# A change to a kernel

A Trainium2 kernel in Tile for eight cores. Each change is traced through the code before it is run; then its result is given, and at the end why.

## The inputs

From the reference program:

~~~python
D_MODEL = 2048
BATCH = 1
SEQ = 256
DEPTH = 1
CTX_LEN = 256
GRID_W = 64
Q_BLOCK = 128
ROPE_THETA = 10000.0
EPS = 1e-6
ADA_CHUNKS = 6
A_HEADS = 16
A_KV_HEADS = 4
A_HEAD_DIM = 128
B_HEADS = 8
B_HEAD_DIM = 64
B_V_DIM = 2 * B_HEAD_DIM
A_Q = A_HEADS * A_HEAD_DIM
A_KV = A_KV_HEADS * A_HEAD_DIM
B_QK = B_HEADS * 2 * B_HEAD_DIM
B_V = B_HEADS * B_V_DIM
KV_WIDTH = 2 * A_KV + B_QK + B_V
IN_WIDTH = KV_WIDTH + A_Q + B_QK + 2 * D_MODEL
D_FF = -(-8 * D_MODEL // (3 * 256)) * 256
kernel_name = "hybrid_gqa_diffattn_prefix_dit_block"
_drawn_inputs = setup_float32
def setup_float32(seed: int = 0) -> dict:
    key = jax.random.key(0)
    ks = jax.random.split(key, 24)
    f32 = jnp.float32
    L = DEPTH
    def w(k, shape, fan_in, s=1.0):
        return jax.random.normal(k, shape, f32) * (s * fan_in ** -0.5)
    def gain(k, shape):
        return 1.0 + 0.05 * jax.random.normal(k, shape, f32)
    return {
        'x': jax.random.normal(ks[0], (BATCH, SEQ, D_MODEL), f32),
        'c': jax.random.normal(ks[1], (BATCH, D_MODEL), f32),
        'ctx': jax.random.normal(ks[2], (BATCH, CTX_LEN, D_MODEL), f32),
        'c_ctx': jax.random.normal(ks[3], (D_MODEL,), f32),
        'w_ada': w(ks[4], (L, D_MODEL, ADA_CHUNKS * D_MODEL), D_MODEL, 0.5),
        'b_ada': 0.02 * jax.random.normal(ks[5], (L, ADA_CHUNKS * D_MODEL), f32),
        'norm1_g': gain(ks[6], (L, D_MODEL)),
        'w_in': w(ks[7], (L, D_MODEL, IN_WIDTH), D_MODEL),
        'q_norm_a': gain(ks[8], (L, A_HEAD_DIM)),
        'k_norm_a': gain(ks[9], (L, A_HEAD_DIM)),
        'q_norm_b': gain(ks[10], (L, B_HEAD_DIM)),
        'k_norm_b': gain(ks[11], (L, B_HEAD_DIM)),
        'lam_q1': 0.1 * jax.random.normal(ks[12], (L, B_HEAD_DIM), f32),
        'lam_k1': 0.1 * jax.random.normal(ks[13], (L, B_HEAD_DIM), f32),
        'lam_q2': 0.1 * jax.random.normal(ks[14], (L, B_HEAD_DIM), f32),
        'lam_k2': 0.1 * jax.random.normal(ks[15], (L, B_HEAD_DIM), f32),
        'subln_g': gain(ks[16], (L, B_V_DIM)),
        'w_br_a': w(ks[17], (L, A_Q, D_MODEL), A_Q),
        'w_br_b': w(ks[18], (L, B_V, D_MODEL), B_V),
        'w_out': w(ks[19], (L, D_MODEL, D_MODEL), D_MODEL),
        'norm2_g': gain(ks[20], (L, D_MODEL)),
        'w_ff_gate': w(ks[21], (L, D_MODEL, D_FF), D_MODEL),
        'w_ff_up': w(ks[22], (L, D_MODEL, D_FF), D_MODEL),
        'w_ff_down': w(ks[23], (L, D_FF, D_MODEL), D_FF),
    }
def setup_float32(seed=0):
    import zlib
    import numpy as np
    out = dict(_drawn_inputs(seed))
    spreads = {}
    factors = {'norm1_g': 8.0,
     'q_norm_a': 8.0,
     'k_norm_a': 8.0,
     'q_norm_b': 8.0,
     'k_norm_b': 8.0,
     'lam_q1': 8.0,
     'lam_k1': 4.166,
     'lam_q2': 64.0,
     'lam_k2': 8.0,
     'subln_g': 7.505,
     'norm2_g': 3.681}
    for name, (base, spread) in spreads.items():
        noise = np.random.default_rng([zlib.crc32(name.encode()), seed]).standard_normal(out[name].shape)
        drawn = base * np.exp(spread * noise) if base else spread * noise
        out[name] = __import__('jax').numpy.asarray(drawn.astype(out[name].dtype))
    for name, factor in factors.items():
        out[name] = (out[name] * factor).astype(out[name].dtype)
    return out
def setup_inputs():
    return {k: jnp.asarray(v).astype(jnp.bfloat16) for k, v in setup_float32(0).items()}
~~~

## The kernel

This version passes the check below. Parts that the changes do not touch are left out, as marked.

~~~python
import math
import numpy as np
import ml_dtypes
import concourse.bass as bass
from concourse import mybir
BF = mybir.dt.bfloat16
F32 = mybir.dt.float32
F16 = mybir.dt.float16
AF = mybir.ActivationFunctionType
ALU = mybir.AluOpType
AX = mybir.AxisListType
C8 = ("core_a", "core_b", "hbm")
EPS = 1e-6
GROUPS = [list(range(8))]
# ... lines 15 to 20 stand in the diff
        "w_ff_gate": (None, None, C8),
        "w_ff_up": (None, None, C8),
        "w_ff_down": (None, C8, None),
    }
def _rope_tables():
    def ang(hd):
        nf = hd // 4
        freqs = (10000.0 ** (-np.arange(nf, dtype=np.float32) / nf)).astype(np.float32)
        row = np.repeat(np.arange(4, dtype=np.float32), 64)
        col = np.tile(np.arange(64, dtype=np.float32), 4)
        return np.concatenate([row[:, None] * freqs, col[:, None] * freqs], axis=-1)
# ... lines 32 to 35 left out
    return np.ascontiguousarray(t.reshape(2, 128, 384).transpose(1, 0, 2))
def kernel(tc, ins, outs):
    nc = tc.nc
    V, A, P, T, S = nc.vector, nc.scalar, nc.gpsimd, nc.tensor, nc.sync
    SYNC = mybir.DependencyInfo(mybir.DependencyClass.Sync, mybir.DependencyReason.DATA)
    hist = []
    def wd(dst, src):
        d = S.dma_start(out=dst, in_=src)
        if len(hist) >= LIMIT:
            tc.add_manual_dep(d.ins, hist[-LIMIT].ins.name, SYNC, reason="bound the loads in flight")
        hist.append(d)
# ... lines 47 to 55 stand in the diff
            return psp.tile([128, 512], F32, tag="b", name=name)
        def bankb(name="pbb"):
            return psp.tile([128, 1024], BF, tag="b", name=name)
# ... lines 59 to 90 stand in the diff
            wada = ins["w_ada"][0].rearrange("(k p) c -> p k c", p=128)
            def load_ada(ch, step=4):
                w = slot()[:, 0:4096].rearrange("p (k c) -> p k c", k=16)
                for k in range(0, 16, step):
# ... lines 95 to 146 stand in the diff
                for j in range(2):
                    pm = bank()
# ... lines 149 to 193 stand in the diff
                    V.tensor_tensor(out=TA[:, rt, 0, i, :], in0=rope[:, rt, 0:128], in1=gq[:, o:o + 128], op=ALU.mult)
                    V.tensor_tensor(out=TA[:, rt, 1, i, 0:64], in0=rope[:, rt, 192:256], in1=gq[:, o + 64:o + 128], op=ALU.mult)
                    V.tensor_tensor(out=TA[:, rt, 1, i, 64:128], in0=rope[:, rt, 256:320], in1=gq[:, o:o + 64], op=ALU.mult)
                for i, o in ((0, 320), (1, 256)):
                    V.tensor_tensor(out=TB[:, rt, 0, i, :], in0=rope[:, rt, 128:192], in1=gq[:, o:o + 64], op=ALU.mult)
                    V.tensor_tensor(out=TB[:, rt, 1, i, 0:32], in0=rope[:, rt, 320:352], in1=gq[:, o + 32:o + 64], op=ALU.mult)
                    V.tensor_tensor(out=TB[:, rt, 1, i, 32:64], in0=rope[:, rt, 352:384], in1=gq[:, o:o + 32], op=ALU.mult)
            lp = cst.tile([128, 2, 64], F32, name="lp")
            V.tensor_tensor(out=lp[:], in0=lamv[:, 0:4:2, :], in1=lamv[:, 1:4:2, :], op=ALU.mult)
            ls = cst.tile([128, 2], F32, name="ls")
# ... lines 204 to 211 left out
            pB = [bank() for _ in range(2)]
            for k in range(16):
                w = wi[k // 4][:, k % 4, :]
                for rt in range(2):
                    lh = hT[:, k, 128 * rt:128 * rt + 128]
                    T.matmul(pA[rt][:, 0:384], lh, w[:, 0:384], start=(k == 0), stop=(k == 15))
                    T.matmul(pB[rt][:], lh, w[:, 384:896], start=(k == 0), stop=(k == 15))
            qk = cst.tile([128, 2, 5, 128], F16, name="qk")
            kc = cst.tile([128, 2, 2, 128], F16, name="kc")
            vv = cst.tile([128, 4, 2, 128], BF, name="vv")
# ... lines 222 to 228 stand in the diff
                ms = tmp.tile([128, 7], F32, tag="ms", name="ms")
                V.reduce_sum(ms[:, 0:3], sq[:, 0:384].rearrange("p (u d) -> p u d", u=3), axis=AX.X)
                V.reduce_sum(ms[:, 3:7], sq[:, 384:640].rearrange("p (u d) -> p u d", u=4), axis=AX.X)
# ... lines 232 to 245 stand in the diff
                V.tensor_tensor(out=t1a[:, 2, :], in0=xa[:, 2, :], in1=TA[:, rt, 0, 1, :], op=ALU.mult)
                for h in range(2):
                    lo, hi = 64 * h, 64 * h + 64
                    so, sh = 64 - 64 * h, 128 - 64 * h
                    P.tensor_tensor(out=t2a[:, 0:2, lo:hi], in0=xa[:, 0:2, so:sh], in1=TA[:, rt, 1, 0:1, lo:hi].to_broadcast([128, 2, 64]), op=ALU.mult)
                    P.tensor_tensor(out=t2a[:, 2, lo:hi], in0=xa[:, 2, so:sh], in1=TA[:, rt, 1, 1, lo:hi], op=ALU.mult)
                V.tensor_tensor(out=qk[:, rt, 0:3, :], in0=t1a, in1=t2a, op=ALU.add)
                x4 = xb.rearrange("p (u s) d -> p u s d", u=2)
                t1b = t1[:, 384:640].rearrange("p (u s d) -> p u s d", u=2, s=2)
                t2b = t2[:, 384:640].rearrange("p (u s d) -> p u s d", u=2, s=2)
                V.tensor_tensor(out=t1b, in0=x4, in1=TB[:, rt, 0, :, :].unsqueeze(2).to_broadcast([128, 2, 2, 64]), op=ALU.mult)
                for h in range(2):
                    lo, hi = 32 * h, 32 * h + 32
# ... lines 259 to 278 stand in the diff
                ms = tmp.tile([128, 3], F32, tag="msc", name="msc")
                V.reduce_sum(ms[:, 0:1], sq[:, 0:128], axis=AX.X)
                V.reduce_sum(ms[:, 1:3], sq[:, 128:256].rearrange("p (u d) -> p u d", u=2), axis=AX.X)
                V.tensor_scalar(out=ms[:], in0=ms[:], scalar1=EPS, scalar2=None, op0=ALU.add)
                rr = tmp.tile([128, 3], F32, tag="rrc", name="rrc")
                P.tensor_tensor(out=rr[:], in0=ms[:], in1=mhalf[:, 0:3], op=ALU.pow)
                V.scalar_tensor_tensor(out=kc[:, rt, 0, :], in0=pC[rt][:, 0:128], scalar=rr[:, 0:1], in1=gq[:, 128:256], op0=ALU.mult, op1=ALU.mult)
                for s in range(2):
# ... lines 287 to 293 stand in the diff
                    T.transpose(pk[:, i * 512 + rt * 128:i * 512 + rt * 128 + 128], kc[:, rt, i, :], identh[:])
                    T.transpose(pk[:, i * 512 + 256 + rt * 128:i * 512 + 384 + rt * 128], qk[:, rt, u, :], identh[:])
            V.tensor_copy(kT[:].rearrange("p a b -> p (a b)"), pk[:])
            pq = bankh()
# ... lines 298 to 314 stand in the diff
                V.tensor_scalar(out=nb[:], in0=nm[:], scalar1=scale, scalar2=None, op0=ALU.mult)
                pr = tmp.tile([128, 512], BF, tag="pr", bufs=4, name="pr")
                sm = tmp.tile([128, 1], F32, tag="sm", bufs=8, name="sm")
                A.activation(pr[:], ps[:], AF.Exp, bias=nb[:], scale=scale, accum_out=sm[:])
                rc = tmp.tile([128, 1], F32, tag="rc", bufs=8, name="rc")
                V.reciprocal(rc[:], sm[:])
                return pr, rc
            def attend(pair, vidx):
                pt = bankb("pT")
                for i, (pr, rc) in enumerate(pair):
# ... lines 325 to 335 left out
            for qt in range(2):
# ... lines 337 to 341 left out
                V.tensor_scalar(out=o0[:], in0=po[:, 0:128], scalar1=pair[0][1][:], scalar2=None, op0=ALU.mult)
                o1 = tmp.tile([128, 128], F32, tag="o1", name="o1")
                V.scalar_tensor_tensor(out=o1[:], in0=po[:, 128:256], scalar=nl[:], in1=o0[:], op0=ALU.mult, op1=ALU.add)
                so = tmp.tile([128, 1], F32, tag="so", name="so")
                oj = tmp.tile([128, 128], F32, tag="oj", name="oj")
                A.activation(oj[:], o1[:], AF.Square, scale=128 ** -0.5, accum_out=so[:])
                V.tensor_scalar(out=so[:], in0=so[:], scalar1=EPS, scalar2=None, op0=ALU.add)
                ro = tmp.tile([128, 1], F32, tag="ro", name="ro")
                P.tensor_tensor(out=ro[:], in0=so[:], in1=mhalf[:, 0:1], op=ALU.pow)
                ob = tmp.tile([128, 128], BF, tag="ob", name="ob")
# ... lines 352 to 358 stand in the diff
                po = attend(pair, 0)
                for i in range(2):
                    oa = tmp.tile([128, 128], BF, tag="oa", name="oa")
# ... lines 362 to 382 stand in the diff
            V.tensor_copy(gm[:, 1, :], ad[:, 3, :, 0])
            dg = cst.tile([128, 2, 128], BF, name="dg")
            for j in range(2):
                P.tensor_scalar(out=dg[:, j, :], in0=ident[:], scalar1=gm[:, 1, j:j + 1], scalar2=None, op0=ALU.mult)
            A2 = cst.tile([128, 8, 2], F32, name="A2")
            V.scalar_tensor_tensor(out=A2[:], in0=g2[:, :, 1, :], scalar=1.0, in1=n2g.rearrange("p (r j) -> p r j", r=8), op0=ALU.add, op1=ALU.mult)
            xs = hbuf[:, 0:4128].rearrange("p (k n) -> p k n", k=16)
            V.tensor_copy(xs[:, :, 256].rearrange("p (r j) -> p r j", r=8), g2[:, :, 0, :])
            pxo = bankb()
            for j in range(2):
# ... lines 393 to 396 left out
            wbb = slot()[:, 0:2048].rearrange("p (k c) -> p k c", k=8)
            for k in range(0, 8, 4):
                wd(wbb[:, k:k + 4, :], ins["w_br_b"][0].rearrange("(k p) c -> p k c", p=128)[:, k:k + 4, :])
            wba = slot()[:, 0:4096].rearrange("p (k c) -> p k c", k=16)
            for k in range(0, 16, 4):
                wd(wba[:, k:k + 4, :], ins["w_br_a"][0].rearrange("(k p) c -> p k c", p=128)[:, k:k + 4, :])
            wot = slot()[:, 0:4096].rearrange("p (k c) -> p k c", k=16)
            for k in range(0, 16, 4):
                wd(wot[:, k:k + 4, :], ins["w_out"][0].rearrange("(k p) c -> p k c", p=128)[:, k:k + 4, :])
            mg = cst.tile([128, 2, 256], BF, name="mg")
# ... lines 407 to 419 stand in the diff
                bcast(bufB[:, j, :, :], mg[:, j, :])
            xn_ = cst.tile([128, 2, 256], BF, name="xnew")
            pw = [bank("pw") for _ in range(2)]
            for jj in range(2):
# ... lines 424 to 430 stand in the diff
                bcast(bx[:, j, :, :], xn_[:, j, :])
                A.activation(sq2[:, j, :], xn_[:, j, :], AF.Square, scale=2048 ** -0.5)
            pss = bank("pss")
            for t in range(2):
                for j in range(2):
                    T.matmul(pss[:, t:t + 1], sq2[:, j, 128 * t:128 * t + 128], ones[:, 0:1], start=(j == 0), stop=(j == 1))
            ssl = cst.tile([128, 2], F32, name="ssl")
            V.tensor_copy(ssl[:], pss[:, 0:2])
            bcast(gss[:], ssl[:])
            ss2 = cst.tile([128, 2], F32, name="ss2")
            V.reduce_sum(ss2[:], gss[:].rearrange("p r t -> p t r"), axis=AX.X)
            V.tensor_scalar(out=ss2[:], in0=ss2[:], scalar1=EPS, scalar2=None, op0=ALU.add)
            rs2 = cst.tile([128, 2], F32, name="rs2")
            P.tensor_tensor(out=rs2[:], in0=ss2[:], in1=mhalf[:, 0:2], op=ALU.pow)
# ... lines 445 to 465 stand in the diff
                    if r % 2 == 0:
# ... lines 467 to 507 stand in the diff
                for s in range(0, 8):
# ... lines 509 to 516 stand in the diff
                        A.copy(pT[:, j, s, :], pd[:, 0:256])
                bcast(bufB[:, j, :, :], pT[:, j, :, :], pat="R p S f -> S p R f", form="rearrange")
            fin = cst.tile([128, 2, 256], BF, name="fin")
            bo = bufA[:].rearrange("p r a b -> p (r a b)")[:, 0:4096].rearrange("p (t r b) -> p t r b", t=2, r=8)
            pf = [bank("pf") for _ in range(2)]
            for t in range(2):
                for j in range(2):
                    o = pf[t][:, 128 * j:128 * j + 128]
                    T.matmul(o, xn_[:, j, 128 * t:128 * t + 128], ident[:], start=True, stop=False)
                    for r in range(8):
# ... lines 527 to 533 left out
~~~

## The check

Each version is built for the chip and then run in the instruction-level simulator with its race detector on. The run must end, and the outputs must be finite and agree with the reference within bounds. A version can fail by a data race, a semaphore race, a deadlock, NaN or inf, wrong values, a read of memory that it has not written, or a refusal by the build. The simulator fills memory that was never written with NaN and refuses most reads of bytes that still belong to an earlier tile. Tile gives a tile its slot at its first write; tiles of one tag take their slots in the order in which the code first writes them, while other ready work may be reordered; a deadlock over slots is found when the kernel is built.

## Change 1, to the kernel above

~~~diff
--- before.py
+++ after.py
@@ -15,6 +15,7 @@
 LIMIT = 4
 def input_shard_spec():
     return {
+        "ctx": (None, C8, None),
         "w_br_a": (None, None, C8),
         "w_br_b": (None, None, C8),
         "w_out": (None, None, C8),
@@ -47,9 +48,10 @@
         return d
     ident_d = nc.inline_tensor(np.eye(128, dtype=np.float32).astype(ml_dtypes.bfloat16), "ident_const")
     identh_d = nc.inline_tensor(np.eye(128, dtype=np.float16), "identh_const")
+    grp_d = nc.inline_tensor(np.kron(np.eye(32, dtype=np.float32), np.ones((4, 4), dtype=np.float32)), "grp_const")
     rope_d = nc.inline_tensor(_rope_tables(), "rope_const")
     with tc.sbuf_pool(name="cst", bufs=1) as cst, \
-         tc.sbuf_pool(name="ring", bufs=9) as ring, \
+         tc.sbuf_pool(name="ring", bufs=12) as ring, \
          tc.sbuf_pool(name="tmp", bufs=2) as tmp, \
          tc.psum_pool(name="ps", bufs=8) as psp:
         def bank(name="pb"):
@@ -59,32 +61,50 @@
         def bankh(name="pbh"):
             return psp.tile([128, 1024], F16, tag="b", name=name)
         def slot():
-            return ring.tile([128, 5632], BF, tag="w", name="w")
+            return ring.tile([128, 4224], BF, tag="w", name="w")
         g1 = cst.tile([128, 8, 2, 2, 2], F32, name="g1")
         g2 = cst.tile([128, 8, 2, 2], F32, name="g2")
         gss = cst.tile([128, 8, 2], F32, name="gss")
-        bufA = cst.tile([128, 8, 3, 256], BF, name="bufA")
+        bufA = cst.tile([128, 8, 2, 256], BF, name="bufA")
+        bufO = cst.tile([128, 8, 256], BF, name="bufO")
         bufB = cst.tile([128, 2, 8, 256], BF, name="bufB")
-        with tc.collective(replica_groups=GROUPS, shared_outs=[g1[:], g2[:], gss[:], bufA[:], bufB[:]], sems=13) as cc:
+        hbuf = cst.tile([128, 8224], BF, name="hbuf")
+        hT = hbuf[:, 0:4096].bitcast(F16).rearrange("p (k n) -> p k n", k=16)
+        hcT = hbuf[:, 4096:8192].bitcast(F16).rearrange("p (k n) -> p k n", k=16)
+        cg = bufA[:].rearrange("p j r n -> p (j r n)")[:, 0:4096].bitcast(F16).rearrange("p (r k n) -> p r k n", r=8, k=16)
+        xg = bufB[:].rearrange("p j r n -> p (j r n)").bitcast(F16).rearrange("p (r k n) -> p r k n", r=8, k=16)
+        with tc.collective(replica_groups=GROUPS, shared_outs=[g1[:], g2[:], gss[:], bufA[:], bufB[:], bufO[:]], sems=15) as cc:
             sem = list(cc.sems)
-            def bcast(dst, src, pat="R p f -> S p R f", form="repeat"):
+            def send(dst, src, pat="R p f -> S p R f", form="repeat"):
                 s = sem.pop(0)
                 inc = cc.remote_dma_broadcast_einops(dst, src, remote_sem=s, **{form: pat})
-                cc.wait_inc(s, inc, acquire=[dst])
-            xsl = slot()
-            xt = [xsl[:, 2048 * t:2048 * t + 2048] for t in range(2)]
+                return lambda **k: cc.wait_inc(s, inc, acquire=[dst], **k)
+            def bcast(*a, block=False, **k):
+                send(*a, **k)(block_collective=block)
             sv = cst.tile([128, 128], BF, name="sv")
+            tgb = cst.tile([128, 1024], F32, name="tgb")
+            xc = tgb[:, 0:512].bitcast(BF).rearrange("p (i d) -> p i d", i=2)
+            xcn = tgb[:, 512:1024].bitcast(F16).rearrange("p (i d) -> p i d", i=2)
+            tg = tgb[:].rearrange("p (a j n) -> p a j n", a=2, j=2)
+            sq2 = cst.tile([128, 2, 256], F32, name="sq2")
+            xst = sq2[:].rearrange("p j n -> p (j n)").bitcast(F16).rearrange("p (i k n) -> p i k n", i=2, k=16)
+            scr = cst.tile([128, 2, 384], F32, name="scr")
+            act = scr[:].rearrange("p t n -> p (t n)").bitcast(BF).rearrange("p (k n) -> p k n", k=6)
+            TA = cst.tile([128, 2, 2, 2, 128], F32, name="TA")
+            wl = TA[:].rearrange("p a b c d -> p (a b c d)").bitcast(BF).rearrange("p (k g c) -> p k g c", k=16, g=2)
             A.dma_start(out=sv[0:16, :], in_=ins["c"][0].rearrange("(k p) -> k p", p=128))
             A.dma_start(out=sv[16:32, :], in_=ins["c_ctx"][:].rearrange("(k p) -> k p", p=128))
-            wd(xt[0][:], ins["x"][0, 0:128, :])
-            wd(xt[1][:], ins["x"][0, 128:256, :])
+            ident = cst.tile([128, 128], BF, name="ident")
+            S.dma_start(out=ident[:], in_=ident_d[:])
+            S.dma_start(out=xc[:, 1, :], in_=ins["ctx"][0].rearrange("n (q d) -> (n q) d", q=4))
             pid = S.partition_id()
-            ident = cst.tile([128, 128], BF, name="ident")
-            A.dma_start(out=ident[:], in_=ident_d[:])
-            identh = cst.tile([128, 128], F16, name="identh")
-            A.dma_start(out=identh[:], in_=identh_d[:])
+            S.dma_start(out=xc[:, 0, :], in_=ins["x"][0, bass.ds(pid * 32, 32), :].rearrange("n (q d) -> (n q) d", q=4))
             A.dma_start(out=sv[32:48, :], in_=ins["norm1_g"][0].rearrange("(k p) -> k p", p=128))
             A.dma_start(out=sv[48:64, :], in_=ins["norm2_g"][0].rearrange("(k p) -> k p", p=128))
+            grp = cst.tile([128, 128], F32, name="grp")
+            S.dma_start(out=grp[:], in_=grp_d[:])
+            identh = cst.tile([128, 128], F16, name="identh")
+            P.dma_start(out=identh[:], in_=identh_d[:])
             bav = ins["b_ada"][0].rearrange("(c r j q) -> c r j q", c=6, r=8, j=2)
             for j in range(2):
                 S.dma_start(out=sv[64 + 6 * j:70 + 6 * j, :], in_=bav[:, bass.ds(pid, 1), j, :].rearrange("c r q -> (c r) q"))
@@ -95,52 +115,54 @@
                     wd(w[:, k:k + step, :], wada[:, k:k + step, bass.ds(pid * 256 + 2048 * ch, 256)])
                 return w
             wa = {0: load_ada(0), 1: load_ada(1)}
-            rope = cst.tile([128, 2, 384], F32, name="rope")
-            A.dma_start(out=rope[:], in_=rope_d[:])
+            rope = scr
             gq = cst.tile([128, 512], BF, name="gq")
-            for nm, o, w_ in (("q_norm_a", 0, 128), ("k_norm_a", 128, 128), ("q_norm_b", 256, 64), ("k_norm_b", 320, 64), ("subln_g", 384, 128)):
-                A.dma_start(out=gq[:, o:o + w_], in_=ins[nm][0].partition_broadcast(128))
             lamv = cst.tile([128, 4, 64], BF, name="lamv")
-            for i, nm in enumerate(("lam_q1", "lam_k1", "lam_q2", "lam_k2")):
-                A.dma_start(out=lamv[:, i, :], in_=ins[nm][0].partition_broadcast(128))
+            def load_small():
+                P.dma_start(out=rope[:], in_=rope_d[:])
+                for nm, o, w_ in (("q_norm_a", 0, 128), ("k_norm_a", 128, 128), ("q_norm_b", 256, 64), ("k_norm_b", 320, 64), ("subln_g", 384, 128)):
+                    P.dma_start(out=gq[:, o:o + w_], in_=ins[nm][0].partition_broadcast(128))
+                for i, nm in enumerate(("lam_q1", "lam_k1", "lam_q2", "lam_k2")):
+                    P.dma_start(out=lamv[:, i, :], in_=ins[nm][0].partition_broadcast(128))
             mhalf = cst.tile([128, 16], F32, name="mhalf")
             P.memset(mhalf[:], -0.5)
             ones = cst.tile([128, 128], F32, name="ones")
             P.memset(ones[:], 1.0)
             win = ins["w_in"][0].rearrange("(k p) c -> p k c", p=128)
-            kvh = S.snap(pid // 2) if False else None
             QKV = ((0, 256, 3072, "q"), (256, 128, 0, "h"), (384, 128, 1024, "u"), (512, 128, 512, "h"),
                    (640, 128, 2048, "u"), (768, 128, 5120, "u"))
-            GT = ((896, 256, 6144, "q"), (1152, 256, 8192, "q"))
+            GT = (6144, 8192)
             def coff(base, kind):
                 if kind == "q":
                     return pid * 256 + base
                 if kind == "h":
                     return (pid >> 1) * 128 + base
                 return pid * 128 + base
-            wi = [slot().rearrange("p (k c) -> p k c", k=4) for _ in range(4)]
-            def load_win(segs):
-                for g in range(4):
-                    for o, w_, base, kind in segs:
-                        wd(wi[g][:, :, o:o + w_], win[:, 4 * g:4 * g + 4, bass.ds(coff(base, kind), w_)])
-            load_win(QKV)
-            csl = slot()
-            ct = [csl[:, 2048 * t:2048 * t + 2048] for t in range(2)]
-            for t in range(2):
-                wd(ct[t][:], ins["ctx"][0, 128 * t:128 * (t + 1), :])
-            load_win(GT)
+            wi = [slot()[:, 0:3584].rearrange("p (k c) -> p k c", k=4) for _ in range(4)]
+            for g in range(4):
+                for o, w_, base, kind in QKV:
+                    wd(wi[g][:, :, o:o + w_], win[:, 4 * g:4 * g + 4, bass.ds(coff(base, kind), w_)])
+            wgt = [slot()[:, 0:4096].rearrange("p (k c) -> p k c", k=16) for _ in range(2)]
+            for ab in range(2):
+                for k in range(0, 16, 4):
+                    wd(wgt[ab][:, k:k + 4, :], win[:, k:k + 4, bass.ds(pid * 256 + GT[ab], 256)])
             xo = cst.tile([128, 2, 256], BF, name="xo")
             wd(xo[:], ins["x"][0].rearrange("(t p) c -> p t c", p=128)[:, :, bass.ds(pid * 256, 256)])
+            for ch in range(2, 6):
+                wa[ch] = load_ada(ch)
+            svT = cst.tile([128, 76], F32, name="svT")
             pv = bankb()
-            T.transpose(pv[:, 0:76], sv[0:76, :], ident[0:76, 0:76])
-            svT = cst.tile([128, 76], F32, name="svT")
-            V.tensor_copy(svT[:], pv[:, 0:76])
+            T.transpose(pv[:, 0:32], sv[0:32, :], ident[0:32, 0:32])
+            V.tensor_copy(svT[:, 0:32], pv[:, 0:32])
             th = cst.tile([128, 32], F32, name="th")
             A.activation(th[:], svT[:, 0:32], AF.Tanh, scale=0.5)
             V.tensor_scalar(out=th[:], in0=th[:], scalar1=0.5, scalar2=0.5, op0=ALU.mult, op1=ALU.add)
             sc = cst.tile([128, 16, 2], F16, name="sc")
             V.tensor_tensor(out=sc[:].rearrange("p k c -> p c k"), in0=th[:].rearrange("p (c k) -> p c k", c=2),
                             in1=svT[:, 0:32].rearrange("p (c k) -> p c k", c=2), op=ALU.mult)
+            pv2 = bankb()
+            T.transpose(pv2[:, 0:76], sv[0:76, :], ident[0:76, 0:76])
+            V.tensor_copy(svT[:, 32:76], pv2[:, 32:76])
             n1g = svT[:, 32:48]
             n2g = svT[:, 48:64]
             def ada_mv(w, ch, out2):
@@ -149,45 +171,48 @@
                     for k in range(16):
                         T.matmul(pm[:, 0:2], w[:, k, 128 * j:128 * j + 128], sc[:, k, :], start=(k == 0), stop=(k == 15))
                     V.tensor_scalar(out=out2[j], in0=pm[:, 0:2], scalar1=svT[:, 64 + 6 * j + ch:65 + 6 * j + ch], scalar2=None, op0=ALU.add)
-            def rows_norm(tiles, nm, junk, junk2):
-                ss = cst.tile([128, 2], F32, name=f"ss{nm}")
-                A.activation(junk, tiles[0][:], AF.Square, accum_out=ss[:, 0:1])
-                V.scalar_tensor_tensor(out=junk2, in0=tiles[1][:], scalar=1.0, in1=tiles[1][:], op0=ALU.mult, op1=ALU.mult, accum_out=ss[:, 1:2])
-                V.tensor_scalar(out=ss[:], in0=ss[:], scalar1=1.0 / 2048, scalar2=EPS, op0=ALU.mult, op1=ALU.add)
-                rs = cst.tile([128, 2], F32, name=f"rs{nm}")
-                P.tensor_tensor(out=rs[:], in0=ss[:], in1=mhalf[:, 0:2], op=ALU.pow)
-                for t in range(2):
-                    V.tensor_scalar(out=tiles[t].bitcast(F16), in0=tiles[t][:], scalar1=rs[:, t:t + 1], scalar2=None, op0=ALU.mult)
-                return [tl.bitcast(F16) for tl in tiles]
-            def transp4(tiles, b):
+            ssq = cst.tile([128, 2], F32, name="ssq")
+            jk = tmp.tile([128, 640], F32, tag="f", bufs=4, name="jk")
+            jk2 = tmp.tile([128, 640], F32, tag="f", bufs=4, name="jk2")
+            V.scalar_tensor_tensor(out=jk[:, 0:512], in0=xc[:, 0, :], scalar=1.0, in1=xc[:, 0, :], op0=ALU.mult, op1=ALU.mult, accum_out=ssq[:, 0:1])
+            A.activation(jk2[:, 0:512], xc[:, 1, :], AF.Square, accum_out=ssq[:, 1:2])
+            psq = bank("psq")
+            T.matmul(psq[:, 0:2], grp[:], ssq[:], start=True, stop=True)
+            rsx = cst.tile([128, 2], F32, name="rsx")
+            V.tensor_scalar(out=rsx[:], in0=psq[:, 0:2], scalar1=1.0 / 2048, scalar2=EPS, op0=ALU.mult, op1=ALU.add)
+            P.tensor_tensor(out=rsx[:], in0=rsx[:], in1=mhalf[:, 0:2], op=ALU.pow)
+            V.tensor_scalar(out=xcn[:, 0, :], in0=xc[:, 0, :], scalar1=rsx[:, 0:1], scalar2=None, op0=ALU.mult)
+            A.activation(xcn[:, 1, :], xc[:, 1, :], AF.Copy, scale=rsx[:, 1:2])
+            for i in range(2):
                 pt = bankh()
-                for kk in range(4):
-                    for t in range(2):
-                        k = 4 * b + kk
-                        T.transpose(pt[:, kk * 256 + t * 128:kk * 256 + t * 128 + 128], tiles[t][:, 128 * k:128 * k + 128], identh[:])
-                return pt
-            hbuf = cst.tile([128, 8224], BF, name="hbuf")
-            hT = hbuf[:, 0:8192].bitcast(F16).rearrange("p (k n) -> p k n", k=16)
+                for c in range(4):
+                    T.transpose(pt[:, 128 * c:128 * c + 128], xcn[:, i, 128 * c:128 * c + 128], identh[:])
+                V.tensor_copy(xst[:, i, :, :].rearrange("p (q c) n -> p c n q", q=4), pt[:, 0:512].rearrange("p (c n q) -> p c n q", c=4, q=4))
+            wait_x = send(xg.rearrange("p r k n -> p r (k n)"), xst[:, 0, :, :].rearrange("p k n -> p (k n)"))
             A1 = cst.tile([128, 8, 2, 2], F32, name="A1")
-            def modulate(dst, src, k, cond):
-                r, j = k // 2, k % 2
-                sca, shi = A1[:, r, j, cond:cond + 1], g1[:, r, 0, j, cond:cond + 1]
-                if k % 2 == 0:
-                    V.tensor_scalar(out=dst, in0=src, scalar1=sca, scalar2=shi, op0=ALU.mult, op1=ALU.add)
-                else:
-                    A.activation(dst, src, AF.Identity, bias=shi, scale=sca)
-            xt = rows_norm(xt, "x", hbuf[:, 0:2048], hbuf[:, 2048:4096])
-            xTp = [transp4(xt, b) for b in range(4)]
+            wait_c = send(cg.rearrange("p r k n -> p r (k n)"), xst[:, 1, :, :].rearrange("p k n -> p (k n)"))
             m1 = cst.tile([128, 2, 2, 2], F32, name="m1")
             for ch in range(2):
                 ada_mv(wa[ch], ch, [m1[:, ch, j, :] for j in range(2)])
-            bcast(g1[:].rearrange("p r a b c -> p r (a b c)"), m1[:].rearrange("p a b c -> p (a b c)"))
+            wait_1 = send(g1[:].rearrange("p r a b c -> p r (a b c)"), m1[:].rearrange("p a b c -> p (a b c)"))
+            wait_x()
+            wait_1()
+            wait_c()
+            load_small()
             V.scalar_tensor_tensor(out=A1[:], in0=g1[:, :, 1, :, :], scalar=1.0,
                                    in1=n1g.rearrange("p (r j) -> p r j", r=8).unsqueeze(3).to_broadcast([128, 8, 2, 2]),
                                    op0=ALU.add, op1=ALU.mult)
-            for k in range(16):
-                modulate(hT[:, k, 0:256], xTp[k // 4][:, (k % 4) * 256:(k % 4) * 256 + 256], k, 0)
-            TA = cst.tile([128, 2, 2, 2, 128], F32, name="TA")
+            def modulate(hdst, src, cond):
+                for k in range(16):
+                    r, j = k // 2, k % 2
+                    sca, shi = A1[:, r, j, cond:cond + 1], g1[:, r, 0, j, cond:cond + 1]
+                    dst, s_ = hdst[:, k, :].rearrange("p (r n) -> p r n", r=8), src[:, :, k, :]
+                    if k % 3 != 2:
+                        V.tensor_scalar(out=dst, in0=s_, scalar1=sca, scalar2=shi, op0=ALU.mult, op1=ALU.add)
+                    else:
+                        A.activation(dst, s_, AF.Identity, bias=shi, scale=sca)
+            modulate(hT, xg, 0)
+            modulate(hcT, cg, 1)
             TB = cst.tile([128, 2, 2, 2, 64], F32, name="TB")
             for rt in range(2):
                 for i, o in ((0, 0), (1, 128)):
@@ -222,7 +247,7 @@
             for rt in range(2):
                 a3 = pA[rt][:, 0:384].rearrange("p (u d) -> p u d", u=3)
                 b2 = pB[rt][:].rearrange("p (u d) -> p u d", u=4)[:, 0:4:3, :]
-                sq = tmp.tile([128, 640], F32, tag="f", bufs=6, name="sq")[:, 0:640]
+                sq = tmp.tile([128, 640], F32, tag="f", bufs=4, name="sq")[:, 0:640]
                 A.activation(sq[:, 0:384], pA[rt][:, 0:384], AF.Square, scale=128 ** -0.5)
                 A.activation(sq[:, 384:640].rearrange("p (u d) -> p u d", u=2), b2, AF.Square, scale=64 ** -0.5)
                 A.copy(vv[:, 2 + rt, :, :], pB[rt][:, 128:384].rearrange("p (u d) -> p u d", u=2))
@@ -232,14 +257,14 @@
                 V.tensor_scalar(out=ms[:], in0=ms[:], scalar1=EPS, scalar2=None, op0=ALU.add)
                 rr = tmp.tile([128, 7], F32, tag="rr", name="rr")
                 P.tensor_tensor(out=rr[:], in0=ms[:], in1=mhalf[:, 0:7], op=ALU.pow)
-                xn = tmp.tile([128, 640], F32, tag="f", bufs=6, name="xn")[:, 0:640]
+                xn = tmp.tile([128, 640], F32, tag="f", bufs=4, name="xn")[:, 0:640]
                 xa = xn[:, 0:384].rearrange("p (u d) -> p u d", u=3)
                 xb = xn[:, 384:640].rearrange("p (u d) -> p u d", u=4)
                 V.tensor_tensor(out=xa, in0=a3, in1=rr[:, 0:3].unsqueeze(2).to_broadcast([128, 3, 128]), op=ALU.mult)
                 V.tensor_tensor(out=xb.rearrange("p (u s) d -> p u s d", u=2), in0=b2.rearrange("p u (s d) -> p u s d", s=2),
                                 in1=rr[:, 3:7].rearrange("p (u s) -> p u s", u=2).unsqueeze(3).to_broadcast([128, 2, 2, 64]), op=ALU.mult)
-                t1 = tmp.tile([128, 640], F32, tag="f", bufs=6, name="t1")[:, 0:640]
-                t2 = tmp.tile([128, 640], F32, tag="f", bufs=6, name="t2")[:, 0:640]
+                t1 = tmp.tile([128, 640], F32, tag="f", bufs=4, name="t1")[:, 0:640]
+                t2 = tmp.tile([128, 640], F32, tag="f", bufs=4, name="t2")[:, 0:640]
                 t1a = t1[:, 0:384].rearrange("p (u d) -> p u d", u=3)
                 t2a = t2[:, 0:384].rearrange("p (u d) -> p u d", u=3)
                 V.tensor_tensor(out=t1a[:, 0:2, :], in0=xa[:, 0:2, :], in1=TA[:, rt, 0, 0:1, :].to_broadcast([128, 2, 128]), op=ALU.mult)
@@ -259,20 +284,13 @@
                     so, sh = 32 - 32 * h, 64 - 32 * h
                     V.tensor_tensor(out=t2b[:, :, :, lo:hi], in0=x4[:, :, :, so:sh], in1=TB[:, rt, 1, :, lo:hi].unsqueeze(2).to_broadcast([128, 2, 2, 32]), op=ALU.mult)
                 V.tensor_tensor(out=qk[:, rt, 3:5, :].rearrange("p u (s d) -> p u s d", s=2), in0=t1b, in1=t2b, op=ALU.add)
-            jsl = slot()
-            ct = rows_norm(ct, "c", jsl[:, 0:2048], jsl[:, 2048:4096])
-            for b in range(4):
-                pt = transp4(ct, b)
-                for kk in range(4):
-                    k = 4 * b + kk
-                    modulate(hT[:, k, 256:512], pt[:, kk * 256:kk * 256 + 256], k, 1)
             pC = [bank() for _ in range(2)]
             for k in range(16):
                 w = wi[k // 4][:, k % 4, :]
                 for rt in range(2):
-                    T.matmul(pC[rt][:], hT[:, k, 256 + 128 * rt:384 + 128 * rt], w[:, 256:768], start=(k == 0), stop=(k == 15))
+                    T.matmul(pC[rt][:], hcT[:, k, 128 * rt:128 * rt + 128], w[:, 256:768], start=(k == 0), stop=(k == 15))
             for rt in range(2):
-                sq = tmp.tile([128, 640], F32, tag="f", bufs=6, name="sqc")[:, 0:256]
+                sq = tmp.tile([128, 640], F32, tag="f", bufs=4, name="sqc")[:, 0:256]
                 A.activation(sq[:, 0:128], pC[rt][:, 0:128], AF.Square, scale=128 ** -0.5)
                 A.activation(sq[:, 128:256], pC[rt][:, 128:256], AF.Square, scale=64 ** -0.5)
                 A.copy(vv[:, rt, :, :], pC[rt][:, 256:512].rearrange("p (u d) -> p u d", u=2))
@@ -287,7 +305,8 @@
                     V.scalar_tensor_tensor(out=kc[:, rt, 1, 64 * s:64 * s + 64], in0=pC[rt][:, 128 + 64 * s:192 + 64 * s], scalar=rr[:, 1 + s:2 + s],
                                            in1=gq[:, 320:384], op0=ALU.mult, op1=ALU.mult)
             kT = cst.tile([128, 2, 512], F16, name="kT")
-            qT = cst.tile([128, 3, 256], F16, name="qT")
+            qT = cst.tile([128, 4, 256], F16, name="qT")
+            P.memset(qT[:, 2:4, :], 0.0)
             pk = bankh()
             for i, u in ((0, 2), (1, 3)):
                 for rt in range(2):
@@ -298,17 +317,14 @@
             for i, u in ((0, 0), (1, 1), (2, 4)):
                 for rt in range(2):
                     T.transpose(pq[:, i * 256 + rt * 128:i * 256 + rt * 128 + 128], qk[:, rt, u, :], identh[:])
-            V.tensor_copy(qT[:].rearrange("p a b -> p (a b)"), pq[:, 0:768])
+            V.tensor_copy(qT[0:64, 2, :], pq[0:64, 512:768])
+            A.copy(qT[64:128, 3, :], pq[64:128, 512:768])
+            V.tensor_copy(qT[:, 0:2, :].rearrange("p a b -> p (a b)"), pq[:, 0:512])
             oT = cst.tile([128, 3, 256], BF, name="oT")
             def scores(qt, inst):
                 ps = bank("sc")
-                if inst < 2:
-                    T.matmul(ps[:], qT[:, inst, 128 * qt:128 * qt + 128], kT[:, 0, :], start=True, stop=True)
-                    scale = 128 ** -0.5
-                else:
-                    s = inst - 2
-                    T.matmul(ps[:], qT[64 * s:64 * s + 64, 2, 128 * qt:128 * qt + 128], kT[64 * s:64 * s + 64, 1, :], start=True, stop=True)
-                    scale = 64 ** -0.5
+                T.matmul(ps[:], qT[:, inst, 128 * qt:128 * qt + 128], kT[:, inst // 2, :], start=True, stop=True)
+                scale = 128 ** -0.5 if inst < 2 else 64 ** -0.5
                 nm = tmp.tile([128, 1], F32, tag="nm", bufs=8, name="nm")
                 V.tensor_reduce(out=nm[:], in_=ps[:], axis=AX.X, op=ALU.max, negate=True)
                 nb = tmp.tile([128, 1], F32, tag="nb", bufs=8, name="nb")
@@ -352,7 +368,7 @@
                 V.scalar_tensor_tensor(out=ob[:], in0=o1[:], scalar=ro[:], in1=sg[:], op0=ALU.mult, op1=ALU.mult)
                 T.transpose(pob[:, 128 * qt:128 * qt + 128], ob[:], ident[:])
             V.tensor_copy(oT[:, 2, :], pob[:, 0:256])
-            bcast(bufA[:, :, 2, :], oT[:, 2, :])
+            bcast(bufO[:], oT[:, 2, :], block=True)
             poa = bankb("poa")
             for qt in range(2):
                 pair = [scores(qt, 0), scores(qt, 1)]
@@ -362,21 +378,18 @@
                     V.tensor_scalar(out=oa[:], in0=po[:, 128 * i:128 * i + 128], scalar1=pair[i][1][:], scalar2=None, op0=ALU.mult)
                     T.transpose(poa[:, 256 * i + 128 * qt:256 * i + 128 * qt + 128], oa[:], ident[:])
             V.tensor_copy(oT[:, 0:2, :].rearrange("p a b -> p (a b)"), poa[:, 0:512])
-            bcast(bufA[:, :, 0:2, :].rearrange("p r a b -> p r (a b)"), oT[:, 0:2, :].rearrange("p a b -> p (a b)"))
-            tg = cst.tile([128, 2, 2, 256], F32, name="tg")
+            bcast(bufA[:].rearrange("p r a b -> p r (a b)"), oT[:, 0:2, :].rearrange("p a b -> p (a b)"))
             for ab in range(2):
                 for j in range(2):
                     pg = bank("pg")
-                    c0 = 896 + 256 * ab + 128 * j
                     for k in range(16):
-                        T.matmul(pg[:, 0:256], wi[k // 4][:, k % 4, c0:c0 + 128], hT[:, k, 0:256], start=(k == 0), stop=(k == 15))
+                        T.matmul(pg[:, 0:256], wgt[ab][:, k, 128 * j:128 * j + 128], hT[:, k, :], start=(k == 0), stop=(k == 15))
                     A.activation(tg[:, ab, j, :], pg[:, 0:256], AF.Tanh, scale=0.5)
             m2 = cst.tile([128, 2, 2], F32, name="m2")
             gm = cst.tile([128, 2, 2], F32, name="gm")
             ad = cst.tile([128, 4, 2, 2], F32, name="ad")
             for ch in range(2, 6):
-                w = load_ada(ch)
-                ada_mv(w, ch, [ad[:, ch - 2, j, :] for j in range(2)])
+                ada_mv(wa[ch], ch, [ad[:, ch - 2, j, :] for j in range(2)])
             V.tensor_copy(m2[:], ad[:, 1:3, :, 0])
             bcast(g2[:].rearrange("p r a b -> p r (a b)"), m2[:].rearrange("p a b -> p (a b)"))
             V.tensor_scalar(out=gm[:, 0, :], in0=ad[:, 0, :, 0], scalar1=0.5, scalar2=None, op0=ALU.mult)
@@ -407,13 +420,13 @@
             pbb = [bank("pbb") for _ in range(2)]
             for j in range(2):
                 for r in range(8):
-                    T.matmul(pbb[j][:, 0:256], wbb[:, r, 128 * j:128 * j + 128], bufA[:, r, 2, :], start=(r == 0), stop=(r == 7))
+                    T.matmul(pbb[j][:, 0:256], wbb[:, r, 128 * j:128 * j + 128], bufO[:, r, :], start=(r == 0), stop=(r == 7))
             for j in range(2):
                 pba = bank("pba")
                 for k in range(16):
                     T.matmul(pba[:, 0:256], wba[:, k, 128 * j:128 * j + 128], bufA[:, k // 2, k % 2, :], start=(k == 0), stop=(k == 15))
-                ma = tmp.tile([128, 640], F32, tag="f", bufs=6, name="ma")[:, 0:256]
-                mb = tmp.tile([128, 640], F32, tag="f", bufs=6, name="mb")[:, 0:256]
+                ma = tmp.tile([128, 640], F32, tag="f", bufs=4, name="ma")[:, 0:256]
+                mb = tmp.tile([128, 640], F32, tag="f", bufs=4, name="mb")[:, 0:256]
                 V.scalar_tensor_tensor(out=mb[:], in0=tg[:, 1, j, :], scalar=1.0, in1=pbb[j][:, 0:256], op0=ALU.add, op1=ALU.mult)
                 V.scalar_tensor_tensor(out=ma[:], in0=tg[:, 0, j, :], scalar=1.0, in1=pba[:, 0:256], op0=ALU.add, op1=ALU.mult)
                 V.tensor_tensor(out=mg[:, j, :], in0=ma[:], in1=mb[:], op=ALU.add)
@@ -424,7 +437,6 @@
                 for j in range(2):
                     for r in range(8):
                         T.matmul(pw[j][:, 0:256], wot[:, 2 * r + jj, 128 * j:128 * j + 128], bufB[:, jj, r, :], start=(jj == 0 and r == 0), stop=(jj == 1 and r == 7))
-            sq2 = cst.tile([128, 2, 256], F32, name="sq2")
             bx = bufA[:].rearrange("p r a b -> p (r a b)")[:, 0:4096].rearrange("p (j r b) -> p j r b", j=2, r=8)
             for j in range(2):
                 V.scalar_tensor_tensor(out=xn_[:, j, :], in0=pw[j][:, 0:256], scalar=gm[:, 0, j:j + 1], in1=xoT[:, j, :], op0=ALU.mult, op1=ALU.add)
@@ -445,21 +457,24 @@
             identf = cst.tile([128, 128], F32, name="identf")
             P.tensor_copy(identf[:], ident[:])
             drs = cst.tile([128, 2, 128], F32, name="drs")
-            prs = bank("prs")
-            for t in range(2):
-                V.tensor_scalar(out=drs[:, t, :], in0=identf[:], scalar1=rs2[:, t:t + 1], scalar2=None, op0=ALU.mult)
-                T.matmul(prs[:, 128 * t:128 * t + 128], ones[:], drs[:, t, :], start=True, stop=True)
             rB = cst.tile([128, 256], F32, name="rB")
-            V.tensor_copy(rB[:], prs[:, 0:256])
-            wgu = []
+            def make_rB():
+                prs = bank("prs")
+                for t in range(2):
+                    V.tensor_scalar(out=drs[:, t, :], in0=identf[:], scalar1=rs2[:, t:t + 1], scalar2=None, op0=ALU.mult)
+                    T.matmul(prs[:, 128 * t:128 * t + 128], ones[:], drs[:, t, :], start=True, stop=True)
+                V.tensor_copy(rB[:], prs[:, 0:256])
             fg = ins["w_ff_gate"][0].rearrange("(k p) c -> p k c", p=128)
             fu = ins["w_ff_up"][0].rearrange("(k p) c -> p k c", p=128)
-            for g in range(4):
-                w = slot().rearrange("p (k c) -> p k c", k=4)
-                for k in (0, 2):
-                    wd(w[:, k:k + 2, 0:704], fg[:, 4 * g + k:4 * g + k + 2, :])
-                    wd(w[:, k:k + 2, 704:1408], fu[:, 4 * g + k:4 * g + k + 2, :])
-                wgu.append(w)
+            wgu = {}
+            for k0 in range(0, 16, 3):
+                n = min(3, 16 - k0)
+                w = slot()[:, 0:1408 * n].rearrange("p (k g c) -> p k g c", k=n, g=2)
+                for gu, f_ in enumerate((fg, fu)):
+                    wd(w[:, :, gu, :], f_[:, k0:k0 + n, :])
+                P.tensor_copy(wl[:, k0:k0 + n, :, :], w[:, :, :, 640:704])
+                for k in range(n):
+                    wgu[k0 + k] = w[:, k, :, :]
             for j in range(2):
                 for r in range(8):
                     k = 2 * r + j
@@ -467,41 +482,51 @@
                         V.tensor_scalar(out=xs[:, k, 0:256], in0=bx[:, j, r, :], scalar1=A2[:, r, j:j + 1], scalar2=None, op0=ALU.mult)
                     else:
                         A.activation(xs[:, k, 0:256], bx[:, j, r, :], AF.Copy, scale=A2[:, r, j:j + 1])
-            act = cst.tile([128, 6, 256], BF, name="act")
+            P.memset(act[64:128, 5, :], 0.0)
             korder = [2 * r for r in range(8)] + [2 * r + 1 for r in range(8)]
-            def ff_group(fts):
-                pg = {f: (bank("pgt"), bank("pup")) for f in fts}
+            def ff_mm(fts):
+                pg = {f: [bank("pgu") for _ in range(2 if f < 5 else 1)] for f in fts}
                 for half in range(2):
                     for f in fts:
-                        n = 128 if f < 5 else 64
-                        for gu in range(2):
+                        for gu, pb in enumerate(pg[f]):
                             for i in range(8):
                                 k = korder[half * 8 + i]
-                                T.matmul(pg[f][gu][0:n, 0:257], wgu[k // 4][:, k % 4, 704 * gu + 128 * f:704 * gu + 128 * f + n], xs[:, k, 0:257],
-                                         start=(half == 0 and i == 0), stop=(half == 1 and i == 7))
-                for f in fts:
+                                lh = wgu[k][:, gu, 128 * f:128 * f + 128] if f < 5 else wl[:, k, :, :].rearrange("p a b -> p (a b)")
+                                T.matmul(pb[:, 0:257], lh, xs[:, k, 0:257], start=(half == 0 and i == 0), stop=(half == 1 and i == 7))
+                return pg
+            def ff_ev(pg):
+                for f, pb in pg.items():
                     n = 128 if f < 5 else 64
-                    pgt, pup = pg[f]
+                    pgt = pb[0][0:n]
+                    pup = pb[1] if f < 5 else pb[0][64:128]
+                    rb = rB[:] if f < 5 else rB[64:128]
                     bs = tmp.tile([128, 2], F32, tag="bs", bufs=4, name="bs")
-                    V.tensor_copy(bs[0:n, 0:1], pgt[0:n, 256:257])
-                    V.tensor_copy(bs[0:n, 1:2], pup[0:n, 256:257])
-                    ta = tmp.tile([128, 640], F32, tag="f", bufs=6, name="ta")[:, 0:256]
-                    tu = tmp.tile([128, 640], F32, tag="f", bufs=6, name="tu")[:, 0:256]
-                    V.tensor_tensor(out=ta[0:n], in0=pgt[0:n, 0:256], in1=rB[0:n], op=ALU.mult)
-                    V.tensor_tensor(out=tu[0:n], in0=pup[0:n, 0:256], in1=rB[0:n], op=ALU.mult)
-                    sl = tmp.tile([128, 640], F32, tag="f", bufs=6, name="sl")[:, 0:256]
+                    V.tensor_copy(bs[0:n, 0:1], pgt[:, 256:257])
+                    V.tensor_copy(bs[0:n, 1:2], pup[:, 256:257])
+                    ta = tmp.tile([128, 640], F32, tag="f", bufs=4, name="ta")[:, 0:256]
+                    tu = tmp.tile([128, 640], F32, tag="f", bufs=4, name="tu")[:, 0:256]
+                    V.tensor_tensor(out=ta[0:n], in0=pgt[:, 0:256], in1=rB[0:n], op=ALU.mult)
+                    V.tensor_tensor(out=tu[0:n], in0=pup[:, 0:256], in1=rb, op=ALU.mult)
+                    sl = tmp.tile([128, 640], F32, tag="f", bufs=4, name="sl")[:, 0:256]
                     A.activation(sl[0:n], ta[0:n], AF.Silu, bias=bs[0:n, 0:1])
                     V.scalar_tensor_tensor(out=act[0:n, f, :], in0=tu[0:n], scalar=bs[0:n, 1:2], in1=sl[0:n], op0=ALU.add, op1=ALU.mult)
-            for fts in ((0, 1), (2, 3), (4, 5)):
-                ff_group(fts)
+            pg = ff_mm((0, 1))
+            make_rB()
+            ff_ev(pg)
+            ff_ev(ff_mm((2, 3)))
+            ff_ev(ff_mm((4, 5)))
             wdn = []
             for g in range(3):
                 w = slot()[:, 0:4096].rearrange("p (k c) -> p k c", k=2)
                 for kk in range(2):
                     k = 2 * g + kk
-                    n = 128 if k < 5 else 64
                     for h in range(2):
-                        wd(w[0:n, kk, 1024 * h:1024 * h + 1024], ins["w_ff_down"][0, 128 * k:128 * k + n, 1024 * h:1024 * h + 1024])
+                        cs_ = slice(1024 * h, 1024 * h + 1024)
+                        if k < 5:
+                            wd(w[:, kk, cs_], ins["w_ff_down"][0, 128 * k:128 * k + 128, cs_])
+                        else:
+                            wd(w[0:64, kk, cs_], ins["w_ff_down"][0, 640:704, cs_])
+                            wd(w[64:128, kk, cs_], ins["w_ff_down"][0, 576:640, cs_])
                 wdn.append(w)
             pT = hbuf[:, 4128:8224].rearrange("p (j s n) -> p j s n", j=2, s=8)
             for j in range(2):
@@ -509,8 +534,7 @@
                     pd = bank("pd")
                     d = 2 * s + j
                     for k in range(6):
-                        n = 128 if k < 5 else 64
-                        T.matmul(pd[:, 0:256], wdn[k // 2][0:n, k % 2, 128 * d:128 * d + 128], act[0:n, k, :], start=(k == 0), stop=(k == 5))
+                        T.matmul(pd[:, 0:256], wdn[k // 2][:, k % 2, 128 * d:128 * d + 128], act[:, k, :], start=(k == 0), stop=(k == 5))
                     if s % 2 == 0:
                         V.tensor_copy(pT[:, j, s, :], pd[:, 0:256])
                     else:
~~~

### Trace

1. The hunks, in order.
- H1: `"ctx": (None, C8, None)`, 32 context rows per core.
- H2: `grp_const`; `ring` goes from 9 to 12 bufs.
- H3: slots shrink to 4224 elements; `bufA` loses its third plane to `bufO`; `hbuf` splits into `hT`/`hcT`; `cg`, `xg`, `xc`, `xcn`, `tg`, `xst`, `act`, `wl` become overlays; `bcast` splits into `send` and a wait; sems 13→15; input loads change.
- H4: weight slots, `load_small`, early `wa[2..5]`, `sv` transposed twice.
- H5: each core normalises 32 rows and broadcasts; `modulate` reads gathered data.
- H6–H9: tag `f` bufs 6→4; the context normalisation goes; `pC` reads `hcT`.
- H10: `qT` gets four planes, two zero-padded.
- H11–H14: `bufO` with `block=True`; `wgt`; preloaded `wa`.
- H15–H17: `make_rB` is delayed; six `wgu` slots; last gate/up tile packed in `wl`; `act` row 5 padded.

2. Ring. Old bytes 9·5632·2 = 101376; new 12·4224·2 = 101376. First writes: wa0, wa1 (slots 0–1), wi0–3 (2–5), wgt0–1 (6–7), wa2–5 (8–11). Then `wbb` takes wa0's slot, `wba` wa1's, `wot` wi0's, the six `wgu` tiles take wi1–3, wgt0–1 and wa2, and `wdn` takes wa3–5. Does a load wait on a release that needs a later load? All twelve first tiles are loaded before any reuse, and their last readers (`ada_mv`, `pA`/`pC`, the gate matmuls) need only those tiles and broadcasts. No cycle. Widths: 4·896 = 3584, 16·256 = 4096, 3·1408 = 4224, 2·2048 = 4096; all fit.

3. Other space. `bufA`+`bufO` equals the old `bufA`; `tgb` equals `tg`; `act` moves into `scr` (−3072 B); tag `f` loses 5120 B; `grp` and `qT` add 512 B each. The total falls.

4. Overlay sizes. `xc`: 512 F32 is 1024 BF, 2·512. `xst`: 512 F32 is 1024 F16, 2·16·32. `act`: 768 F32 is 1536 BF, 6·256. `wl`: 1024 F32 is 2048 BF, 16·2·64. `cg`/`xg`: 4096 elements, 8·16·32. All exact.

5. Row split. `"n (q d) -> (n q) d"` with q=4 gives 128 partitions of 512. `grp` is kron(eye(32), ones(4,4)), so `psq` row (n,q) sums the four quarters of row n; dividing by 2048 is right. Chunk c, lane p holds dimension q·512+c·128+p, so k = 4q+c, which is `"p (q c) n -> p c n q"`. At k=0 (q=0,c=0), k=6 (q=1,c=2) and k=15 (q=3,c=3) the positions agree.

6. `modulate`: k=6 uses r=3, j=0; column 256·3 = 768 = 128·6. The destination row is 32·r+n, and `x` is read at `pid * 32`. The context shard order follows C8 as do the `w_out` columns paired with `pid * 256` in `xo`. Right.

7. First writers. `gq`, `lamv`, `rope` are written in `load_small()`, traced before `TA`, `TB`, `lp`. `svT[:, 32:76]` is copied before `n1g` or the `64 + 6 * j` biases are read. `ssq` gets both columns from two accumulators. `identh`, `grp` are loaded before use. Closed.

8. Semaphores. Printed sends are x, c, g1, bufO, bufA, g2, two bufB, two bx, gss, two final bufB: 13. The old printed count was 11 against 13, so two may lie in the unprinted tail, which defines no use of `bo` on the page. Two new sends match 13→15. Each pop gives a separate semaphore, so no wait shares increments.

9. Can one core overwrite another's `cg` while it is read? Core 0's `bufA` send follows `bcast(bufO[:], oT[:, 2, :], block=True)`. Core 1 sends `bufO` only after `oT[:, 2]`, which needs `kT` and `vv`, hence `pC` over all 16 k, hence every `modulate(hcT, cg, 1)`. By its name, `block_collective` holds later collectives behind that wait, and the old third plane would have made the `bufO` send itself a hazard. The separate `bufO` and the block close this.

10. Can `mg` overwrite `xg`? Core 0's `mg` reads all of `bufA`; core 1 sends its part after `bufO`, which needs `qk`, hence `pA`/`pB`, hence all of `hT`. Ordered. Now the other waits carry `block=False`. `bx` into `bufA`: `xn_` needs both `bufB` planes from every core, and plane 1 is sent after that core's last `pba` read. The final `bufB`: `xs` needs both `bx` halves, and the second half follows `pw[1]`. Data dependences order each reuse.

11. `xst` is read by remote sends, and `sq2` later overwrites it. Peers finish `wait_x` and `wait_c` before their `bufO` sends, and core 0's `sq2` write lies behind data from those. Closed.

12. Tag `f`, four bufs: `jk`, `jk2`, then `sq`, `xn`, `t1`, `t2`. In rt=0 four are live at most; rt=1's `sq` reuses a released one. In `ff_ev`, f=0 takes three, `ta` of f=1 the fourth, `tu` of f=1 takes `ta0`, free after Silu. No cycle.

13. PSUM: `ff_mm((0,1))` opens four banks, `prs` a fifth; the next four take the three left and the one that `prs` frees. Each accumulation group has its own bank, so no start clears another's bits.

14. `qT`: `P.memset(qT[:, 2:4, :], 0.0)` precedes the half copies; plane 2 keeps rows 0–63, plane 3 rows 64–127. Against `kT[:, inst // 2, :]` the other half contributes zero. The vector and scalar reads of `pq` share a bank, and the dependency tracker serialises two engines on one bank within a tensor. Scales are unchanged.

15. The packed tile f=5: `wl[:, k]` flattens to 64 gate then 64 up columns, so `pup` is partitions 64–127. `tu[0:64]` takes `pb[0][64:128]` in PSUM and `rB[64:128]` in SBUF. Is this a vector hang case? The Trainium skill's VectorE page defines the hang for two SBUF tensor inputs in different quadrants; here one is in PSUM and both start at 64. The output starts at 0, and that page's held rule treats input and output quadrants separately; the Trainium skill gives no ban on the shift.

16. `wl` over `TA`: `P.tensor_copy` slices 640:704 come after the rotary reads of that tile. `n` runs 3,3,3,3,3,1 covering k 0–15.

17. `act[64:128, 5, :]` is zeroed and rows 0–63 are written by f=5. `wdn` rows 64–127 for k=5 receive finite rows 576:640, so the product is zero and no NaN arises. All 128 rows are written before the full-height matmul.

18. `hbuf`: `xs` spans 0–4128 and `pT` 4128–8224; both are written after the gate and `pC` matmuls by tracked overlap. Column 257 of `xs` is not read.

19. No fault was found. The riskiest new access is the `bufA` broadcast over peers' `cg`, closed by `bcast(bufO[:], oT[:, 2, :], block=True)`; next is the partition shift in `ff_ev`. The remaining doubt is the exact meaning of `block_collective`. The forecast is a pass.

Verdict before the run: it passes the check (chance of passing: 82 in 100).

### Result

The version passed the check.

## Why change 1 passed

A near version failed with a data race:

~~~text
concourse.bass_interp.WorkerRaceCondition: Worker process crashed during simulation: 1 (exit code 1), 2 (exit code 1), 3 (exit code 1), 4 (exit code 1), 5 (exit code 1), 6 (exit code 1), 7 (exit code 1), 8 (exit code 1)
Worker 1 raised bass_rust.RaceCondition: Multi-core race on bufA_109: prior op issued by core 0, current op issued by core 1 (detected on core 0)
WRITE(bufA_109) without proper synchronization with prior op READ(bufA_109) which is core 0 Activation instruction #16, but this WRITE is only synchronized with core 0 Activation instructions through #7.
[cut]
~~~

From that version to this one:

~~~diff
--- before.py
+++ after.py
@@ -66,5 +66,6 @@
         g2 = cst.tile([128, 8, 2, 2], F32, name="g2")
         gss = cst.tile([128, 8, 2], F32, name="gss")
-        bufA = cst.tile([128, 8, 3, 256], BF, name="bufA")
+        bufA = cst.tile([128, 8, 2, 256], BF, name="bufA")
+        bufO = cst.tile([128, 8, 256], BF, name="bufO")
         bufB = cst.tile([128, 2, 8, 256], BF, name="bufB")
         hbuf = cst.tile([128, 8224], BF, name="hbuf")
@@ -73,12 +74,12 @@
         cg = bufA[:].rearrange("p j r n -> p (j r n)")[:, 0:4096].bitcast(F16).rearrange("p (r k n) -> p r k n", r=8, k=16)
         xg = bufB[:].rearrange("p j r n -> p (j r n)").bitcast(F16).rearrange("p (r k n) -> p r k n", r=8, k=16)
-        with tc.collective(replica_groups=GROUPS, shared_outs=[g1[:], g2[:], gss[:], bufA[:], bufB[:]], sems=15) as cc:
+        with tc.collective(replica_groups=GROUPS, shared_outs=[g1[:], g2[:], gss[:], bufA[:], bufB[:], bufO[:]], sems=15) as cc:
             sem = list(cc.sems)
             def send(dst, src, pat="R p f -> S p R f", form="repeat"):
                 s = sem.pop(0)
                 inc = cc.remote_dma_broadcast_einops(dst, src, remote_sem=s, **{form: pat})
-                return lambda: cc.wait_inc(s, inc, acquire=[dst])
-            def bcast(*a, **k):
-                send(*a, **k)()
+                return lambda **k: cc.wait_inc(s, inc, acquire=[dst], **k)
+            def bcast(*a, block=False, **k):
+                send(*a, **k)(block_collective=block)
             sv = cst.tile([128, 128], BF, name="sv")
             tgb = cst.tile([128, 1024], F32, name="tgb")
@@ -368,5 +369,5 @@
                 T.transpose(pob[:, 128 * qt:128 * qt + 128], ob[:], ident[:])
             V.tensor_copy(oT[:, 2, :], pob[:, 0:256])
-            bcast(bufA[:, :, 2, :], oT[:, 2, :])
+            bcast(bufO[:], oT[:, 2, :], block=True)
             poa = bankb("poa")
             for qt in range(2):
@@ -378,5 +379,5 @@
                     T.transpose(poa[:, 256 * i + 128 * qt:256 * i + 128 * qt + 128], oa[:], ident[:])
             V.tensor_copy(oT[:, 0:2, :].rearrange("p a b -> p (a b)"), poa[:, 0:512])
-            bcast(bufA[:, :, 0:2, :].rearrange("p r a b -> p r (a b)"), oT[:, 0:2, :].rearrange("p a b -> p (a b)"))
+            bcast(bufA[:].rearrange("p r a b -> p r (a b)"), oT[:, 0:2, :].rearrange("p a b -> p (a b)"))
             for ab in range(2):
                 for j in range(2):
@@ -420,5 +421,5 @@
             for j in range(2):
                 for r in range(8):
-                    T.matmul(pbb[j][:, 0:256], wbb[:, r, 128 * j:128 * j + 128], bufA[:, r, 2, :], start=(r == 0), stop=(r == 7))
+                    T.matmul(pbb[j][:, 0:256], wbb[:, r, 128 * j:128 * j + 128], bufO[:, r, :], start=(r == 0), stop=(r == 7))
             for j in range(2):
                 pba = bank("pba")
~~~

The riskiest place is the reuse of `bufA`: `cg` is a view of it, and `modulate(hcT, cg, 1)` reads it on Vector and Activation while peers later push attention outputs into the same bytes.

A plain `cc.wait_inc` executes nothing and holds this core's later accesses to the acquired buffer, so by itself it does not hold a later send that does not access that buffer. In this version the first push after `wait_c()` goes to `bufO`, which `cg` does not cover. `bcast(bufO[:], oT[:, 2, :], block=True)` then runs as a Pool wait and holds this core's next send, the one into `bufA`, until all eight cores' `bufO` parts have arrived. Each core's part comes from `oT[:, 2, :]`, which needs `kT` and `vv`, thus `pC` over all sixteen k, thus every read of `cg`. So no peer is still reading when `bufA` is rewritten.

The near version sent `bcast(bufA[:, :, 2, :], oT[:, 2, :])` with no blocking wait. Its message reports core 1's WRITE of `bufA_109` against core 0's READ, Activation instruction #16, ordered only through #7. That read is likely one of the `A.activation(dst, s_, AF.Identity` lines over `cg`; the message does not name the line. The message supplies the rule that a remote write needs such ordering.

On a chip. No chip run of this version is shown, and a pass in the simulator leaves that open.

The trace in hindsight. Step 9 decided it: separate `bufO`, blocking wait, and the chain through `pC`. It took the meaning of `block_collective` from "By its name", a guess that proved right.

Step 18 holds: `xs` is 16 by 258 and the matmuls read `0:257`, so index 257 is not read.

Two statements are false, without effect on the verdict. Step 1 credits H10 with the four planes of `qT`; the tile and its memset change in H9, and H10 changes the copies and the score matmuls. Step 13 says that each accumulation group has its own bank, but `prs` holds two groups in one bank, one for each `t`. That is harmless, because each group is a single matmul with `start=True, stop=True`: the second start clears bits and not data, and nothing accumulates onto the first group afterwards.

Step 8 counted 13 printed sends: x, c, g1, bufO, bufA, g2, two bufB, two bx, gss, two final bufB, which is 13 on recount; whether the two other semaphores are used is not visible in the printed lines. The result settles the doubts over blocking and the partition shift in step 15 for the checker only.

To carry over. When a gathered buffer is reused as a later broadcast's destination, check that the send is ordered behind data that every peer derived from its reads, for instance by a blocking wait or because the send's own source needs that data, as in step 10; a plain announced wait does not by itself hold a send that does not access the acquired buffer.
